# A change to a kernel

A Trainium2 kernel in Tile. Each change is traced through the code before it is run; then its result is given, and at the end why.

## The reference

~~~python
import jax, jax.numpy as jnp
from jax import lax
import numpy as np
D_MODEL = 1024
BATCH = 1
SEQ = 1024
DEPTH = 1
CHUNK = 64
EPS = 1e-6
N_BRANCH = 2
CONV_DIM = D_MODEL
CONV_WIDTH = 3
SSM_EXPAND = 2
D_SSM = SSM_EXPAND * D_MODEL
SSM_HEAD_DIM = 64
SSM_HEADS = D_SSM // SSM_HEAD_DIM
SSM_GROUPS = 8
SSM_STATE = 128
SSM_CONV_WIDTH = 4
SSM_CONV_DIM = D_SSM + 2 * SSM_GROUPS * SSM_STATE
DT_MIN = 1e-3
DT_MAX = 1e-1
D_FF = 4 * D_MODEL
N_MOD = 6
kernel_name = "hybrid_shortconv_ssd_gated_trunk"
def proj_sizes():
    return (N_BRANCH * D_MODEL,
            CONV_DIM, CONV_DIM, CONV_DIM,
            D_SSM,
            SSM_CONV_DIM,
            SSM_HEADS)
def rms_norm(x, w):
    xf = x.astype(jnp.float32)
    y = xf * lax.rsqrt(jnp.mean(xf * xf, axis=-1, keepdims=True) + EPS)
    return (y * w.astype(jnp.float32)).astype(x.dtype)
def causal_depthwise_conv(x, w):
    k = w.shape[0]
    return lax.conv_general_dilated(
        x, w[:, None, :].astype(x.dtype), window_strides=(1,), padding=((k - 1, 0),),
        dimension_numbers=('NWC', 'WIO', 'NWC'), feature_group_count=x.shape[-1])
def ssd_scan(x, a, b, c):
    bsz, seqlen, h, p = x.shape
    g, n = b.shape[-2:]
    r = h // g
    nc = seqlen // CHUNK
    def to_chunks(t):
        return jnp.moveaxis(t.reshape(bsz, nc, CHUNK, *t.shape[2:]), 1, 0)
    xs = (to_chunks(x.reshape(bsz, seqlen, g, r, p)),
          to_chunks(a.reshape(bsz, seqlen, g, r)),
          to_chunks(b), to_chunks(c))
    tril = jnp.tril(jnp.ones((CHUNK, CHUNK), dtype=bool))[None, :, :, None, None]
    def step(state, inp):
        xq, aq, bq, cq = inp
        a_cum = jnp.cumsum(aq, axis=1)
        seg = a_cum[:, :, None] - a_cum[:, None, :]
        decay = jnp.exp(jnp.where(tril, seg, -jnp.inf))
        scores = jnp.einsum('btgn,bsgn->btsg', cq, bq)
        y_diag = jnp.einsum('btsg,btsgr,bsgrp->btgrp', scores, decay, xq)
        y_off = jnp.einsum('btgn,bgrpn->btgrp', cq, state) * jnp.exp(a_cum)[..., None]
        to_end = jnp.exp(a_cum[:, -1:] - a_cum)
        new_state = (state * jnp.exp(a_cum[:, -1])[..., None, None]
                     + jnp.einsum('bsgn,bsgr,bsgrp->bgrpn', bq, to_end, xq))
        return new_state, y_diag + y_off
    state0 = jnp.zeros((bsz, g, r, p, n), jnp.float32)
    _, y = lax.scan(step, state0, xs)
    return jnp.moveaxis(y, 0, 1).reshape(bsz, seqlen, h, p)
def mixer_sublayer(u, w_in, conv_w, ssm_conv_w, ssm_conv_b, dt_bias, a_log, d_skip,
                   ssm_norm_w, w_conv_out, w_ssm_out, w_o):
    bsz, seqlen, _ = u.shape
    proj = u @ w_in
    split_at = [int(v) for v in np.cumsum(proj_sizes())[:-1]]
    gl, cb, cc, cx, z, xbc, dt = jnp.split(proj, split_at, axis=-1)
    y_conv = cb * causal_depthwise_conv(cc * cx, conv_w)
    p_conv = y_conv @ w_conv_out
    xbc = jax.nn.silu(causal_depthwise_conv(xbc, ssm_conv_w) + ssm_conv_b.astype(xbc.dtype))
    xbc = xbc.astype(jnp.float32)
    xs, bs, cs = jnp.split(xbc, [D_SSM, D_SSM + SSM_GROUPS * SSM_STATE], axis=-1)
    xs = xs.reshape(bsz, seqlen, SSM_HEADS, SSM_HEAD_DIM)
    bs = bs.reshape(bsz, seqlen, SSM_GROUPS, SSM_STATE)
    cs = cs.reshape(bsz, seqlen, SSM_GROUPS, SSM_STATE)
    dt = jax.nn.softplus(dt.astype(jnp.float32) + dt_bias.astype(jnp.float32))
    a = -jnp.exp(a_log.astype(jnp.float32))
    y = ssd_scan(xs * dt[..., None], dt * a, bs, cs)
    y = y + d_skip.astype(jnp.float32)[:, None] * xs
    y = y.reshape(bsz, seqlen, D_SSM) * jax.nn.silu(z.astype(jnp.float32))
    yg = y.reshape(bsz, seqlen, SSM_GROUPS, D_SSM // SSM_GROUPS)
    yg = yg * lax.rsqrt(jnp.mean(yg * yg, axis=-1, keepdims=True) + EPS)
    y = (yg.reshape(bsz, seqlen, D_SSM) * ssm_norm_w.astype(jnp.float32)).astype(u.dtype)
    p_ssm = y @ w_ssm_out
    g_conv, g_ssm = jnp.split(jax.nn.sigmoid(gl), 2, axis=-1)
    merged = g_conv * p_conv + g_ssm * p_ssm
    return merged @ w_o
def setup_inputs(seed: int = 0) -> dict:
    key = jax.random.key(seed)
    ks = jax.random.split(key, 24)
    d_proj = sum(proj_sizes())
    f32 = jnp.float32
    def nrm(k, shape, scale):
        return jax.random.normal(k, shape, f32) * scale
    dt0 = jnp.exp(jax.random.uniform(ks[10], (DEPTH, SSM_HEADS), f32,
                                     np.log(DT_MIN), np.log(DT_MAX)))
    dt_bias = dt0 + jnp.log(-jnp.expm1(-dt0))
    return {
        "x": nrm(ks[0], (BATCH, SEQ, D_MODEL), 1.0),
        "c": nrm(ks[1], (BATCH, D_MODEL), 1.0),
        "w_ada": nrm(ks[2], (DEPTH, D_MODEL, N_MOD * D_MODEL), 0.5 * D_MODEL ** -0.5),
        "b_ada": nrm(ks[3], (DEPTH, N_MOD * D_MODEL), 0.02),
        "ln1": 1.0 + nrm(ks[4], (DEPTH, D_MODEL), 0.1),
        "ln2": 1.0 + nrm(ks[5], (DEPTH, D_MODEL), 0.1),
        "w_in": nrm(ks[6], (DEPTH, D_MODEL, d_proj), D_MODEL ** -0.5),
        "conv_w": nrm(ks[7], (DEPTH, CONV_WIDTH, CONV_DIM), CONV_WIDTH ** -0.5),
        "ssm_conv_w": nrm(ks[8], (DEPTH, SSM_CONV_WIDTH, SSM_CONV_DIM), SSM_CONV_WIDTH ** -0.5),
        "ssm_conv_b": nrm(ks[9], (DEPTH, SSM_CONV_DIM), 0.01),
        "dt_bias": dt_bias,
        "a_log": jnp.log(jax.random.uniform(ks[11], (DEPTH, SSM_HEADS), f32, 1.0, 16.0)),
        "d_skip": 1.0 + nrm(ks[12], (DEPTH, SSM_HEADS), 0.1),
        "ssm_norm_w": 1.0 + nrm(ks[13], (DEPTH, D_SSM), 0.1),
        "w_conv_out": nrm(ks[14], (DEPTH, CONV_DIM, D_MODEL), CONV_DIM ** -0.5),
        "w_ssm_out": nrm(ks[15], (DEPTH, D_SSM, D_MODEL), D_SSM ** -0.5),
        "w_o": nrm(ks[16], (DEPTH, D_MODEL, D_MODEL), D_MODEL ** -0.5),
        "w_up": nrm(ks[17], (DEPTH, D_MODEL, D_FF), D_MODEL ** -0.5),
        "w_down": nrm(ks[18], (DEPTH, D_FF, D_MODEL), D_FF ** -0.5),
        "final_norm": 1.0 + nrm(ks[19], (D_MODEL,), 0.1),
    }
def reference(x, c, w_ada, b_ada, ln1, ln2, w_in, conv_w, ssm_conv_w, ssm_conv_b,
              dt_bias, a_log, d_skip, ssm_norm_w, w_conv_out, w_ssm_out, w_o,
              w_up, w_down, final_norm):
    bsz = x.shape[0]
    c_act = jax.nn.silu(c)
    for i in range(DEPTH):
        mod = (c_act @ w_ada[i] + b_ada[i]).reshape(bsz, N_MOD, D_MODEL)[:, :, None, :]
        shift1, scale1, gate1 = mod[:, 0], mod[:, 1], mod[:, 2]
        shift2, scale2, gate2 = mod[:, 3], mod[:, 4], mod[:, 5]
        u = rms_norm(x, ln1[i]) * (1.0 + scale1) + shift1
        mix = mixer_sublayer(u, w_in[i], conv_w[i], ssm_conv_w[i], ssm_conv_b[i], dt_bias[i],
                             a_log[i], d_skip[i], ssm_norm_w[i], w_conv_out[i],
                             w_ssm_out[i], w_o[i])
        x = x + gate1 * mix
        u2 = rms_norm(x, ln2[i]) * (1.0 + scale2) + shift2
        hid = jnp.square(jax.nn.relu(u2 @ w_up[i]))
        x = x + gate2 * (hid @ w_down[i])
    return rms_norm(x, final_norm)
_drawn_inputs = setup_inputs
def setup_inputs(seed=0):
    import zlib
    import numpy as np
    out = dict(_drawn_inputs(seed))
    spreads = {}
    factors = {'ssm_conv_b': 8.0, 'd_skip': 7.332, 'ssm_norm_w': 3.407}
    for name, (base, spread) in spreads.items():
        noise = np.random.default_rng([zlib.crc32(name.encode()), seed]).standard_normal(out[name].shape)
        drawn = base * np.exp(spread * noise) if base else spread * noise
        out[name] = __import__('jax').numpy.asarray(drawn.astype(out[name].dtype))
    for name, factor in factors.items():
        out[name] = (out[name] * factor).astype(out[name].dtype)
    return out
~~~

## The kernel

This version passes the check below. Parts that the changes do not touch are left out, as marked.

~~~python
import concourse.bass as bass
import concourse.tile as tile
from concourse import mybir
from concourse.masks import make_identity, make_upper_triangular
F32 = mybir.dt.float32
F32R = mybir.dt.float32r
I32 = mybir.dt.int32
AF = mybir.ActivationFunctionType
ALU = mybir.AluOpType
PSUM = bass.MemoryType.PSUM
DRAM = bass.MemoryType.DRAM
P = 128
T = 1024
H = 512
KT = 8
NH = 32
NG = 8
NC_ = 8
# ... lines 19 to 24 stand in the diff
SCW = CONVW + 24
SCB = SCW + 128
SNW = SCB + 32
BADA = SNW + 16
DSK = BADA + 48
NPAR = DSK + 16
def hybrid_trunk(tc, xT, par, hrows, crow, wada1, wada2, win, wdt, wco, wso, wo, wup, wdn, out):
    nc = tc.nc
    pe, act, dve, pool, sp = nc.tensor, nc.scalar, nc.vector, nc.gpsimd, nc.sync
    def tt(o, a, b, op, eng=dve):
        return eng.tensor_tensor(out=o, in0=a, in1=b, op=op)
    def stt(o, a, s, b, op0, op1):
        return dve.scalar_tensor_tensor(out=o, in0=a, scalar=s, in1=b, op0=op0, op1=op1)
    def tsc(o, a, s1, s2, op0, op1, eng=dve):
        return eng.tensor_scalar(out=o, in0=a, scalar1=s1, scalar2=s2, op0=op0, op1=op1)
    hs = [slice(0, H), slice(H, T)]
    cp = tc.alloc_tile_pool(name="const", bufs=1)
    wp = tc.alloc_tile_pool(name="weights", bufs=4)
    dp = tc.alloc_tile_pool(name="scratch", bufs=1, space=DRAM)
    cp2 = tc.alloc_tile_pool(name="const2", bufs=1, side="right")
    mm = tc.alloc_tile_pool(name="mm", bufs=4, space=PSUM)
    prm = cp.tile([P, NPAR], F32, name="prm")
    ident = cp.tile([P, P], F32, name="ident")
    tri = cp.tile([P, P], F32, name="tri")
    ones = cp.tile([P, P], F32, name="ones")
    onec = cp.tile([P, P], F32R, name="onec")
    mcol = cp.tile([P, 48], F32, name="mcol")
    s1c = cp.tile([P, 8], F32, name="s1c")
# ... lines 53 to 58 stand in the diff
    y_d = dp.tile([16, P, T], F32, name="y_d")
    ac_d = dp.tile([NH, T], F32, name="ac_d")
    ssq_d = dp.tile([NG, T], F32, name="ssq_d")
# ... lines 62 to 67 stand in the diff
        return raw
    def load_w(src, raw=None, eng=dve):
        if raw is None:
            raw = load_raw(src)
        hi = wp.tile([P, T], F32R, name="whi")
        act.copy(hi, raw)
        lo = wp.tile([P, T], F32R, name="wlo")
        tt(lo, raw, hi.bitcast(F32), ALU.subtract, eng=eng)
        return hi, lo
    def split(hi, lo, src):
        act.copy(hi, src)
        tt(lo, src, hi.bitcast(F32), ALU.subtract)
    def shift_split(hi, lo, src, col):
        act.activation(hi, src, AF.Identity, bias=col)
        stt(lo, src, col, hi.bitcast(F32), ALU.add, ALU.subtract)
    def mm3(outs, wh, wl, xh, xl, start, stop):
        for o, h_, l_ in zip(outs, xh, xl):
            pe.matmul(o, lhsT=wh, rhs=h_, start=start, stop=False)
            pe.matmul(o, lhsT=wh, rhs=l_, start=False, stop=False)
        for o, h_ in zip(outs, xh):
            pe.matmul(o, lhsT=wl, rhs=h_, start=False, stop=stop)
    def proj(w, xh, xl, nk=KT, base=0, halves=(0, 1), width=H):
        wh, wl = w
        ps = [mm.tile([P, H], F32, name="mm")[:, :width] for _ in halves]
        for k in range(nk):
            c0 = base + k * P
# ... lines 94 to 99 stand in the diff
        k1, k2 = hs
        def prod(o, w, i, x, first, last):
            for k in range(4):
                s_ = slice(i * H + k * P, i * H + k * P + P)
                for j, (l_, r_) in enumerate(((w[0], x[k][0]), (w[0], x[k][1]), (w[1], x[k][0]))):
                    pe.matmul(o, lhsT=l_[:, s_], rhs=r_, start=first and k == j == 0, stop=k == 3 and j == 2,
                              skip_group_check=True)
        def wsplit(src, n=T):
            hi = wp.tile([P, T], F32R, name="whi")[:, :n]
# ... lines 109 to 112 left out
        wa = wsplit(r0)
# ... lines 114 to 150 left out
        for _ in range(3):
# ... lines 152 to 155 left out
    class Stats:
        def __init__(self, tp, pp, eng, nsum, tag=0, width=H):
            self.tp, self.pp, self.eng, self.nsum, self.tag, self.w = tp, pp, eng, nsum, tag, width
            self.n = 0
        def cols(self, sq, first, last):
            if first:
                self.st = self.pp.tile([P, H], F32, name="st")
            for j in range(self.w // P):
                pe.matmul(self.st[:, j:j + 1], lhsT=sq[:, j * P:j * P + P], rhs=ones[:, 0:1],
                          start=first and j == 0, stop=last, skip_group_check=True)
        def add(self, src):
            n, self.n = self.n, self.n + 1
            acc = self.nsum and n == 0
            s_ = self.tp.tile([P, H], F32, name="sacc" if acc else f"ssq{self.tag}", bufs=2)[:, :self.w]
            act.activation(s_, src, AF.Square)
            if acc:
                self.acc = s_
            elif n < self.nsum:
                self.last_add = tt(self.acc, self.acc, s_, ALU.add, eng=self.eng)
                if n == self.nsum - 1:
                    self.cols(self.acc, True, n == 7)
            else:
                self.cols(s_, n == 0, n == 7)
            if n == 7:
                st = self.st
                nb = self.w // P
                r = rsqrt_eps(self.tp, st[:, 0:nb], 1.0 / T, [P, nb], "nst")
                dg = self.tp.tile([P, 4, P], F32, name="sdg", bufs=1)[:, 0:nb, :]
                self.dg = tt(dg, ident.unsqueeze(1).broadcast_to([P, nb, P]), r.unsqueeze(2).broadcast_to([P, nb, P]), ALU.mult)
                self.rb = self.pp.tile([P, H], F32, name="st")[:, :self.w]
                pe.matmul(self.rb, lhsT=ones, rhs=dg.rearrange("p j t -> p (j t)"), start=True, stop=True)
    up = tc.alloc_tile_pool(name="u", bufs=1, side="right")
    uh = [[up.tile([P, H], F32R, name=f"uh{k}{h}") for h in (0, 1)] for k in range(KT)]
    ul = [[up.tile([P, H], F32R, name=f"ul{k}{h}") for h in (0, 1)] for k in range(KT)]
# ... lines 190 to 360 stand in the diff
    def xbc_tile(win_i, ci, dst):
        ps = proj(load_w(win[win_i]), uh, ul)
        raw = p2t.tile([P, T + 3], F32, name="raw")
        pool.memset(raw[:, 0:3], 0.0)
# ... lines 365 to 378 stand in the diff
        b = gtile(g)
        xbc_tile(b + 0, 2 * g, xs[:, 0, :])
# ... lines 381 to 393 stand in the diff
            acb = p2.tile([P, 4, P], F32, name="acb")
            sp.dma_start(acb, ac_d[4 * g:4 * g + 4, cs].partition_broadcast(P))
            A = psA.tile([P, 512], F32, name="A")
            pe.matmul(A[:, 0:P], lhsT=bf[:, cs], rhs=cf[:, cs], start=True, stop=True)
            pe.transpose(A[:, 128:256], xs[:, 0, cs], ident)
            pe.transpose(A[:, 256:384], xs[:, 1, cs], ident)
            pe.transpose(A[:, 384:512], bf[:, cs], ident)
            smk = p2.tile([P, P], F32, name="smk")
            tt(smk, A[:, 0:P], tri, ALU.mult)
            xd = p2.tile([P, 4, 64], F32, name="xd")
            xq = A[:, 128:384].rearrange("p (r k) -> p r k", r=4)
            tt(xd, xq, dt_t[:, c, 4 * g:4 * g + 4].unsqueeze(2).broadcast_to([P, 4, 64]), ALU.mult)
            if c < NC_ - 1:
                bt = p2.tile([P, P], F32, name="bt")
                act.copy(bt, A[:, 384:512])
                xe = p2.tile([P, 4, 64], F32, name="xe")
                tt(xe, xq, de_t[:, c, 4 * g:4 * g + 4].unsqueeze(2).broadcast_to([P, 4, 64]), ALU.mult)
# ... lines 411 to 419 stand in the diff
                pe.matmul(Bk[o:o + 64, P * (r // 2):P * (r // 2) + P], lhsT=xd[:, r, :], rhs=seg[:, r, :],
                          start=True, stop=True, skip_group_check=True)
            ydv = Bk[:, 0:256].rearrange("p (q t) -> p q t", q=2)
            if c > 0:
                for q in (0, 1):
                    pe.matmul(Bk[:, 256 + P * q:256 + P * q + P],
                              lhsT=state[:, 2 * q:2 * q + 2, :].rearrange("p r k -> p (r k)"),
                              rhs=cf[:, cs], start=True, stop=True, skip_group_check=True)
# ... lines 428 to 433 left out
                src = t1
            else:
                src = ydv
# ... lines 437 to 439 left out
            if c < NC_ - 1:
                C = psC.tile([P, H], F32, name="C")[:, 0:256]
                pe.matmul(C, lhsT=bt, rhs=xe.rearrange("p r k -> p (r k)"), start=True, stop=True)
                ns = p2.tile([P, 4, 64], F32, name="state")
                cv = C.rearrange("p (r k) -> p r k", r=4)
                if c == 0:
                    dve.tensor_copy(ns, cv)
                else:
# ... lines 448 to 461 stand in the diff
            pe.matmul(ps, lhsT=onec, rhs=sql, start=False, stop=True)
            act.copy(row, ps[0:1, :])
            act.dma_start(ssq_d[g:g + 1, hs[h]], row)
    cur = proj_group(0)
    for g in range(NG):
        ssd_group(g, *cur)
        if g < NG - 1:
            cur = proj_group(g + 1)
    for p_ in (psC, psB, psA, p2t, p2, p2g[1], p2g[0]):
# ... lines 471 to 479 stand in the diff
        for h in (0, 1):
            act.copy(ccs[:, hs[h]], cps[h])
# ... lines 482 to 498 stand in the diff
    tsc(r, r, 0.5, None, ALU.mult, ALU.bypass)
    act.dma_start(rst_d.rearrange("g (c t) -> (g c) t", t=P), r)
    p3.release()
    d0.release()
    up.release()
    sl = tc.alloc_tile_pool(name="slots", bufs=17, side="right", reuse_waits="tile")
    p4 = tc.alloc_tile_pool(name="p4", bufs=2, side="right", reuse_waits="tile")
    at = [[None, None] for _ in range(8)]
# ... lines 507 to 509 left out
        ps = proj(load_w(wco[f]), ych, ycl)
# ... lines 511 to 514 left out
    for p_ in reversed(ycp):
# ... lines 516 to 518 left out
    yp = [tc.alloc_tile_pool(name=f"yp{i}", bufs=1, reuse_waits="tile") for i in range(7)]
# ... lines 520 to 524 left out
                rb_ = p4.tile([P, T], F32, name="rb")
# ... lines 526 to 547 left out
    for p_ in reversed(yp):
        p_.release()
    p4.release()
    xp = tc.alloc_tile_pool(name="x1", bufs=1, reuse_waits="tile")
    p6 = tc.alloc_tile_pool(name="p6", bufs=2, reuse_waits="tile")
    tp = tc.alloc_tile_pool(name="tops", bufs=1, side="right", reuse_waits="tile")
    pst = tc.alloc_tile_pool(name="pst", bufs=2, space=PSUM)
    x1 = [[None, None] for _ in range(8)]
    u2 = [[None, None] for _ in range(8)]
    for h in (0, 1):
        st = Stats(p6, pst, pool, 7)
        for f in range(8):
            x_ = xp.tile([P, H], F32, name=f"x{f}{h}")
# ... lines 561 to 566 left out
        for k in range(8):
            x_ = x1[k][h]
            stt(x_, x_, s2c[:, k:k + 1], st.rb, ALU.mult, ALU.mult)
            u2[k][h] = [sl.tile([P, H], F32R, name=f"s{h}") for _ in (0, 1)]
            shift_split(*u2[k][h], x_, mcol[:, 24 + k:25 + k])
    u2h, u2l = [[[u2[k][h][i] for h in (0, 1)] for k in range(8)] for i in (0, 1)]
    ws = [load_w(wup[i]) for i in range(4)]
    for h in (0, 1):
        for i in range(4):
            ps, = proj(ws[i], u2h, u2l, halves=(h,))
            r = p6.tile([P, H], F32, name="hid0", bufs=3)
# ... lines 578 to 603 stand in the diff
            act.activation(r, src, AF.Relu)
            act.activation(r, r, AF.Square)
        strassen_pair(pe_, wup[f], wup[f + 1], X, up_evac)
        for i in (0, 1):
            pool.dma_start(hid_d[f + i], hid[i])
    pe_.release()
    tp.release()
    sl.release()
    xp = tc.alloc_tile_pool(name="x2", bufs=1, reuse_waits="tile")
    p7 = tc.alloc_tile_pool(name="p7", bufs=2, reuse_waits="tile")
    x1 = [[xp.tile([P, H], F32, name=f"y{f}{h}") for h in (0, 1)] for f in range(8)]
# ... lines 615 to 623 stand in the diff
        hl = [[t[:, 1, hs[0]], t[:, 1, hs[1]]] for t in hid]
        if b < 7:
            for f in range(8):
                if f % 2 == 0:
                    w = load_w(wdn[b, f // 2])
                if b == 0:
                    for h in (0, 1):
                        sp.dma_start(x1[f][h], x1_d[f, :, hs[h]])
# ... lines 632 to 634 left out
        else:
            ws = [load_w(wdn[b, i]) for i in range(4)]
            for t0, tw, onpool in PARTS:
                h, o = t0 // H, t0 % H
                win_ = slice(o, o + tw)
                st = Stats(p7, pst, pool, 6, width=tw)
                xs_ = [x1[f][h][:, win_] for f in range(8)]
                for f in range(8):
# ... lines 643 to 645 left out
                    st.add(xs_[f])
                    if f in onpool:
                        act.mul(xs_[f], xs_[f], prm[:, FNORM + f:FNORM + f + 1])
                rbs_ = p7.tile([P, H], F32, name="ut")[:, :tw]
                act.copy(rbs_, st.rb)
                for f in range(8):
                    if f in onpool:
                        tt(xs_[f], xs_[f], rbs_, ALU.mult, eng=pool)
# ... lines 654 to 660 stand in the diff
    import concourse.bacc as bacc
    from concourse.bass_utils import run_bass_kernel_spmd
    a = {k: np.asarray(v) for k, v in inputs.items()}
    D = 1024
    def cols(v):
        v = np.asarray(v)
        return v.reshape(-1, P).T
    def tiles(w, kt=KT):
# ... lines 669 to 675 left out
    wada = a["w_ada"][0]
    bada = a["b_ada"][0]
    w_in = a["w_in"][0]
    par = np.concatenate([
# ... lines 680 to 702 left out
        "win": tiles(np.concatenate(order, axis=1)),
# ... lines 704 to 719 left out
~~~

## The check

Each version is built for the chip and then run in the instruction-level simulator with its race detector on. The run must end, and the outputs must be finite and agree with the reference within bounds. A version can fail by a data race, a semaphore race, a deadlock, NaN or inf, wrong values, a read of memory that it has not written, or a refusal by the build. The simulator fills memory that was never written with NaN and refuses most reads of bytes that still belong to an earlier tile. Tile gives a tile its slot at its first write; tiles of one tag take their slots in the order in which the code first writes them, while other ready work may be reordered; a deadlock over slots is found when the kernel is built. The race detector takes semaphore waits and drains, with what follows from them, as order. Queue order serves between TensorE's matmuls and transposes, except in the row-tile case below; on another engine it does not order a compute instruction's write after an earlier compute instruction's read, whatever the distance. It also counts as data races, when nothing orders them, two engines on one PSUM bank and 32-partition quadrant, reads included; two matmuls from different row tiles of one tiling mode into one bank and quadrant; and two Pool instructions in which different Q7 cores both read or both write the same 16 partitions, the cores being counted from each operand's start partition. A wait on an engine's compute instruction covers its earlier compute instructions. Most reads of SBUF or PSUM bytes last written under another tensor's name are refused, padding included.

## Change 1, to the kernel above

~~~diff
--- before.py
+++ after.py
@@ -19,6 +19,7 @@
 EPS = 1e-6
 RSQRT_SEED = 0x5F3759DF
 WARM = 3
+NYE = 4
 PARTS = ((0, 512, (1, 4, 6)), (512, 256, (1, 3, 4, 6)), (768, 256, (2, 5)))
 LN1, LN2, FNORM = 0, 8, 16
 CONVW = 24
@@ -53,6 +54,7 @@
     s2c = cp.tile([P, 8], F32, name="s2c")
     g1c = cp.tile([P, 8], F32, name="g1c")
     cp.tile([P, 24], F32, name="lpad")
+    dcs = cp2.tile([P, 64], F32, name="dc")
     rp = tc.alloc_tile_pool(name="rpad", bufs=1, side="right")
     rp.tile([P, 24], F32, name="rpad")
     gl_d = dp.tile([16, P, T], F32, name="gl_d")
@@ -62,6 +64,8 @@
     rst_d = dp.tile([NG, T], F32, name="rst_d")
     x1_d = dp.tile([8, P, T], F32, name="x1_d")
     hid_d = dp.tile([32, P, T], F32, name="hid_d")
+    z_d = dp.tile([16, P, T], F32, name="z_d")
+    yc_d = dp.tile([NYE, P, T], F32, name="yc_d")
     def load_raw(src):
         raw = wp.tile([P, T], F32, name="wraw", bufs=3)
         sp.dma_start(raw, src)
@@ -94,6 +98,15 @@
             mm3(ps, wh[:, c0:c0 + P], wl[:, c0:c0 + P], [xh[k][h] for h in halves], [xl[k][h] for h in halves],
                 k == 0, k == nk - 1)
         return ps
+    def gtile(g):
+        return 40 + 6 * g
+    def tops_of(x4, c2, dc):
+        t11, t12, t21, t22 = x4
+        tt(t11, t12, t11, ALU.subtract)
+        stt(t12, t22, dc, t12, ALU.add, ALU.subtract)
+        stt(t22, t22, c2, t11, ALU.add, ALU.subtract)
+        stt(t21, t21, c2, t22, ALU.add, ALU.subtract)
+        return t11, t22, t12, t21
     def strassen_pair(tp_, w0, w1, X, evac):
         a, b, c, d = [mm.tile([P, H], F32, name="mm") for _ in range(4)]
         r0, r1 = load_raw(w0), load_raw(w1)
@@ -190,171 +203,247 @@
     d0 = tc.alloc_tile_pool(name="dtc", bufs=1, side="right")
     dt_t = d0.tile([P, NC_, NH], F32, name="dt_t")
     de_t = d0.tile([P, NC_, NH], F32, name="de_t")
-    acum = d0.tile([P, NC_, NH], F32, name="acum")
+    nac = d0.tile([P, NC_, NH], F32, name="nac")
     edec = d0.tile([P, NC_, NH], F32, name="edec")
     hw = d0.tile([P, 128], F32, name="hw")
-    hb = d0.tile([P, 32], F32, name="hb")
-    with tc.tile_pool(name="p0", bufs=2) as p0, tc.tile_pool(name="p0x", bufs=1) as p0x, \
-            tc.tile_pool(name="ps0", bufs=2, space=PSUM) as ps0:
-        cb = p0x.tile([P, T], F32, name="cb")
-        ct = p0.tile([P, T], F32, name="ct", tag="glt")
-        dve.memset(ones, 1.0)
-        dve.tensor_copy(onec, ones)
-        make_identity(nc, ident)
-        make_upper_triangular(nc, tri, val=1.0, diag=True)
-        crw = p0.tile([1, T], F32, name="crw", tag="glt")
-        sp.dma_start(crw, crow)
-        sp.dma_start(prm, par)
+    hb = d0.tile([P, 64], F32, name="hb")[:, 0:32]
+    cbp = tc.alloc_tile_pool(name="cbp", bufs=1)
+    glp = tc.alloc_tile_pool(name="glp", bufs=2)
+    xk = {k: tc.alloc_tile_pool(name=f"xk{k}", bufs=1) for k in (3, 2, 1, 0)}
+    p0x = tc.alloc_tile_pool(name="p0x", bufs=1)
+    p0 = tc.alloc_tile_pool(name="p0", bufs=2)
+    ps0 = tc.alloc_tile_pool(name="ps0", bufs=2, space=PSUM)
+    cb = cbp.tile([P, T], F32, name="cb")
+    ct = glp.tile([P, T], F32, name="ct", tag="glt")
+    dve.memset(ones, 1.0)
+    dve.tensor_copy(onec, ones)
+    make_identity(nc, ident)
+    make_upper_triangular(nc, tri, val=1.0, diag=True)
+    crw = glp.tile([1, T], F32, name="crw", tag="glt")
+    sp.dma_start(crw, crow)
+    sp.dma_start(prm, par)
+    for h in (0, 1):
+        ps = mm.tile([P, H], F32, name="mm")
+        pe.matmul(ps, lhsT=ones[0:1, :], rhs=crw[:, hs[h]], start=True, stop=True)
+        act.activation(ct[:, hs[h]], ps, AF.Tanh, scale=0.5)
+        stt(cb[:, hs[h]], ct[:, hs[h]], 1.0, ps, ALU.add, ALU.mult)
+    xt = [[xk[k % 4].tile([P, H], F32, name=f"x{k}{h}") for h in (0, 1)] for k in range(KT)]
+    wa = {}
+    def load_ada(j):
+        for q in (1, 0):
+            wa[j, q] = p0.tile([P, T], F32, name="wada", bufs=4)
+            sp.dma_start(wa[j, q], wada1[j, :, q])
+    for h in (0, 1):
+        for k in range(KT):
+            sp.dma_start(xt[k][h], xT[k, :, hs[h]])
+    load_ada(0)
+    wps = mm.tile([P, H], F32, name="mm")
+    def gemv(w_, o, eng):
+        if eng is dve:
+            dve.tensor_tensor_reduce(out=w_, in0=w_, in1=cb, scale=0.5, scalar=prm[:, BADA + o:BADA + o + 1],
+                                     op0=ALU.mult, op1=ALU.add, accum_out=mcol[:, o:o + 1])
+        else:
+            tt(w_, w_, cb, ALU.mult, eng=pool)
+            ga = p0.tile([P, 1], F32, name="ga")
+            act.activation(w_, w_, AF.Copy, accum_out=ga)
+            stt(mcol[:, o:o + 1], ga, 0.5, prm[:, BADA + o:BADA + o + 1], ALU.mult, ALU.add)
+    rbs, sts = [], []
+    for h in (0, 1):
+        st = Stats(p0, ps0, pool if h else dve, 6 if h else 8, h)
+        for k in range(KT):
+            st.add(xt[k][h])
+        rb = p0x.tile([P, H], F32, name=f"rb{h}")
+        act.copy(rb, st.rb)
+        rbs.append(rb)
+        sts.append(st)
+        if h == 0:
+            for _ in range(WARM):
+                pe.matmul(wps, lhsT=ones, rhs=xt[0][0], start=True, stop=True)
+    ws = []
+    sps = [[None, None] for _ in range(4)]
+    for h in (0, 1):
+        for f in range(4):
+            pl, nm = (mm, "mm") if f < 2 else (ps0, ("sx", "st")[h])
+            sps[f][h] = pl.tile([P, H], F32, name=nm)
+    for j in range(KT):
+        if j:
+            load_ada(j)
+        if j in (0, 1):
+            for f in range(2):
+                ws.append(load_w(win[2 * j + f], eng=pool))
+        with tc.issue_after((sts[0].dg if j else sts[0].last_add).ins):
+            gemv(wa[j, 1], 8 + j, dve)
+        gemv(wa[j, 0], j, pool if j else dve)
+        stt(s1c[:, j:j + 1], mcol[:, 8 + j:9 + j], 1.0, prm[:, LN1 + j:LN1 + j + 1], ALU.add, ALU.mult)
         for h in (0, 1):
-            ps = mm.tile([P, H], F32, name="mm")
-            pe.matmul(ps, lhsT=ones[0:1, :], rhs=crw[:, hs[h]], start=True, stop=True)
-            act.activation(ct[:, hs[h]], ps, AF.Tanh, scale=0.5)
-            stt(cb[:, hs[h]], ct[:, hs[h]], 1.0, ps, ALU.add, ALU.mult)
-        xt = [[p0x.tile([P, H], F32, name=f"x{k}{h}") for h in (0, 1)] for k in range(KT)]
-        wa = {}
-        def load_ada(j):
-            for q in (1, 0):
-                wa[j, q] = p0.tile([P, T], F32, name="wada", bufs=4)
-                sp.dma_start(wa[j, q], wada1[j, :, q])
+            x_ = xt[j][h]
+            stt(x_, x_, s1c[:, j:j + 1], sts[0].rb if h == j == 0 else rbs[h], ALU.mult, ALU.mult)
+            shift_split(uh[j][h], ul[j][h], x_, mcol[:, j:j + 1])
+        if j == 0:
+            continue
+        for jj in ((0, 1) if j == 1 else (j,)):
+            for h in (0, 1):
+                for f in range(4):
+                    mm3([sps[f][h]], ws[f][0][:, jj * P:jj * P + P], ws[f][1][:, jj * P:jj * P + P],
+                        [uh[jj][h]], [ul[jj][h]], jj == 0, jj == KT - 1)
+    def gl_evac(f, ps):
+        t = glp.tile([P, T], F32, name="glt")
         for h in (0, 1):
-            for k in range(KT):
-                sp.dma_start(xt[k][h], xT[k, :, hs[h]])
-        load_ada(0)
-        wps = mm.tile([P, H], F32, name="mm")
-        def gemv(w_, o, eng):
-            if eng is dve:
-                dve.tensor_tensor_reduce(out=w_, in0=w_, in1=cb, scale=0.5, scalar=prm[:, BADA + o:BADA + o + 1],
-                                         op0=ALU.mult, op1=ALU.add, accum_out=mcol[:, o:o + 1])
-            else:
-                tt(w_, w_, cb, ALU.mult, eng=pool)
-                ga = p0.tile([P, 1], F32, name="ga")
-                act.activation(w_, w_, AF.Copy, accum_out=ga)
-                stt(mcol[:, o:o + 1], ga, 0.5, prm[:, BADA + o:BADA + o + 1], ALU.mult, ALU.add)
-        rbs, sts = [], []
-        for h in (0, 1):
-            st = Stats(p0, ps0, pool if h else dve, 6 if h else 8, h)
-            for k in range(KT):
-                st.add(xt[k][h])
-            rb = p0x.tile([P, H], F32, name=f"rb{h}")
-            act.copy(rb, st.rb)
-            rbs.append(rb)
-            sts.append(st)
-            if h == 0:
-                for _ in range(WARM):
-                    pe.matmul(wps, lhsT=ones, rhs=xt[0][0], start=True, stop=True)
-        ws = []
-        sps = [[None, None] for _ in range(4)]
-        for h in (0, 1):
-            for f in range(4):
-                pl, nm = (mm, "mm") if f < 2 else (ps0, ("sx", "st")[h])
-                sps[f][h] = pl.tile([P, H], F32, name=nm)
-        for j in range(KT):
-            if j:
-                load_ada(j)
-            if j in (0, 1):
-                for f in range(2):
-                    ws.append(load_w(win[2 * j + f], eng=pool))
-            with tc.issue_after((sts[0].dg if j else sts[0].last_add).ins):
-                gemv(wa[j, 1], 8 + j, dve)
-            gemv(wa[j, 0], j, pool if j else dve)
-            stt(s1c[:, j:j + 1], mcol[:, 8 + j:9 + j], 1.0, prm[:, LN1 + j:LN1 + j + 1], ALU.add, ALU.mult)
-            for h in (0, 1):
-                x_ = xt[j][h]
-                stt(x_, x_, s1c[:, j:j + 1], sts[0].rb if h == j == 0 else rbs[h], ALU.mult, ALU.mult)
-                shift_split(uh[j][h], ul[j][h], x_, mcol[:, j:j + 1])
-            if j == 0:
-                continue
-            for jj in ((0, 1) if j == 1 else (j,)):
-                for h in (0, 1):
-                    for f in range(4):
-                        mm3([sps[f][h]], ws[f][0][:, jj * P:jj * P + P], ws[f][1][:, jj * P:jj * P + P],
-                            [uh[jj][h]], [ul[jj][h]], jj == 0, jj == KT - 1)
-        def gl_evac(f, ps):
-            t = p0.tile([P, T], F32, name="glt")
-            for h in (0, 1):
-                act.activation(t[:, hs[h]], ps[h], AF.Tanh, scale=0.5)
-            act.dma_start(gl_d[f], t)
-        for f in range(4):
-            gl_evac(f, sps[f])
-        dtb = p0x.tile([P, NH], F32, name="dtb")
-        sp.dma_start(dtb, hrows[0].partition_broadcast(P))
-        alg = p0x.tile([P, NH], F32, name="alg")
-        sp.dma_start(alg, hrows[1].partition_broadcast(P))
-        wdr = p0x.tile([P, KT, NH], F32, name="wdr")
-        sp.dma_start(wdr, wdt)
-        wd = p0x.tile([P, KT, 2 * NH], F32R, name="wd")
-        act.copy(wd[:, :, 0:NH], wdr)
-        tt(wd[:, :, NH:2 * NH], wdr, wd[:, :, 0:NH].bitcast(F32), ALU.subtract)
-        dtT = p0x.tile([2 * NH, T], F32, name="dtT", tag="dact")
-        for h in (0, 1):
-            ps = ps0.tile([P, H], F32, name="st")
-            for k in range(KT):
-                pe.matmul(ps[:2 * NH], lhsT=wd[:, k, :], rhs=uh[k][h], start=k == 0, stop=False)
-                pe.matmul(ps[:2 * NH], lhsT=wd[:, k, :], rhs=ul[k][h], start=False, stop=k == KT - 1)
-            act.copy(dtT[:, hs[h]], ps[:2 * NH])
-        sel = p0x.tile([2 * NH, NH], F32, name="sel")
-        tt(sel, ident[:2 * NH, 0:NH], ident[:2 * NH, NH:2 * NH], ALU.add)
+            act.activation(t[:, hs[h]], ps[h], AF.Tanh, scale=0.5)
+        act.dma_start(gl_d[f], t)
+    for f in range(4):
+        gl_evac(f, sps[f])
+    p0.release()
+    p0x.release()
+    ws = [load_w(win[f]) for f in (4, 5)]
+    tks, X = [], {n: [] for n in ("11", "21", "22", "T1", "T2", "T3", "T4")}
+    dc1 = dcs[:, 8:12]
+    tt(dc1, mcol[:, 4:8], mcol[:, 0:4], ALU.subtract)
+    for k in range(4):
+        tks.append(tc.alloc_tile_pool(name=f"tk{k}", bufs=1, side="right", reuse_waits="tile"))
+        for i, t in zip((0, 1, 2, 3), tops_of(xt[k] + xt[k + 4], mcol[:, 4 + k:5 + k], dc1[:, k:k + 1])):
+            o = [tks[-1].tile([P, H], F32R, name=f"t{i}{j}") for j in (0, 1)]
+            split(*o, t)
+            X[f"T{i + 1}"].append(o)
+        X["11"].append([uh[k][0], ul[k][0]])
+        X["21"].append([uh[k + 4][0], ul[k + 4][0]])
+        X["22"].append([uh[k + 4][1], ul[k + 4][1]])
+        xk[k].release()
+    for f in (4, 5):
+        gl_evac(f, proj(ws[f - 4], uh, ul))
+    p0d = tc.alloc_tile_pool(name="p0d", bufs=1, reuse_waits="tile")
+    dtb = p0d.tile([P, NH], F32, name="dtb")
+    sp.dma_start(dtb, hrows[0].partition_broadcast(P))
+    alg = p0d.tile([P, NH], F32, name="alg")
+    sp.dma_start(alg, hrows[1].partition_broadcast(P))
+    wdr = p0d.tile([P, KT, NH], F32, name="wdr")
+    sp.dma_start(wdr, wdt)
+    wd = p0d.tile([P, KT, 2 * NH], F32R, name="wd")
+    act.copy(wd[:, :, 0:NH], wdr)
+    tt(wd[:, :, NH:2 * NH], wdr, wd[:, :, 0:NH].bitcast(F32), ALU.subtract)
+    dtT = p0d.tile([2 * NH, T], F32, name="dtT", tag="dact")
+    for h in (0, 1):
         ps = ps0.tile([P, H], F32, name="st")
-        for c in range(NC_):
-            pe.matmul(ps[:, c * NH:c * NH + NH], lhsT=dtT[:, c * P:c * P + P], rhs=sel, start=True, stop=True)
-        C2 = NC_ * NH
-        def sm(name):
-            return p0x.tile([P, C2], F32, name=name)
-        def as3(a):
-            return a.rearrange("p (c h) -> p c h", c=NC_)
-        v = sm("v")
-        tt(as3(v), as3(ps[:, :C2]), dtb.unsqueeze(1).broadcast_to([P, NC_, NH]), ALU.add)
-        ev = sm("ev")
-        act.activation(ev, v, AF.Abs)
-        act.activation(ev, ev, AF.Exp, scale=-1.0)
-        den = sm("den")
-        tsc(den, ev, 2.0, None, ALU.add, ALU.bypass)
-        dve.reciprocal(den, den)
-        tt(ev, ev, den, ALU.mult)
-        z2 = sm("z2")
-        tt(z2, ev, ev, ALU.mult)
-        tsc(den, z2, 2.0 / 19.0, 2.0 / 17.0, ALU.mult, ALU.add)
-        for n in (15, 13, 11, 9, 7, 5, 3, 1):
-            tt(den, den, z2, ALU.mult)
-            tsc(den, den, 2.0 / n, None, ALU.add, ALU.bypass)
-        tt(den, den, ev, ALU.mult)
-        dtf = dt_t.rearrange("p c h -> p (c h)")
-        stt(dtf, v, 0.0, den, ALU.max, ALU.add)
-        act.activation(alg, alg, AF.Exp)
-        stt(as3(z2), dt_t, -1.0, alg.unsqueeze(1).broadcast_to([P, NC_, NH]), ALU.mult, ALU.mult)
-        strict = p0x.tile([P, P], F32, name="strict")
-        tsc(strict, tri, -1.0, 1.0, ALU.mult, ALU.add)
+        for k in range(KT):
+            pe.matmul(ps[:2 * NH], lhsT=wd[:, k, :], rhs=uh[k][h], start=k == 0, stop=False)
+            pe.matmul(ps[:2 * NH], lhsT=wd[:, k, :], rhs=ul[k][h], start=False, stop=k == KT - 1)
+        act.copy(dtT[:, hs[h]], ps[:2 * NH])
+    sel = p0d.tile([2 * NH, NH], F32, name="sel")
+    tt(sel, ident[:2 * NH, 0:NH], ident[:2 * NH, NH:2 * NH], ALU.add)
+    ps = ps0.tile([P, H], F32, name="st")
+    for c in range(NC_):
+        pe.matmul(ps[:, c * NH:c * NH + NH], lhsT=dtT[:, c * P:c * P + P], rhs=sel, start=True, stop=True)
+    C2 = NC_ * NH
+    def sm(name):
+        return p0d.tile([P, C2], F32, name=name)
+    def as3(a):
+        return a.rearrange("p (c h) -> p c h", c=NC_)
+    v = sm("v")
+    tt(as3(v), as3(ps[:, :C2]), dtb.unsqueeze(1).broadcast_to([P, NC_, NH]), ALU.add)
+    ev = sm("ev")
+    act.activation(ev, v, AF.Abs)
+    act.activation(ev, ev, AF.Exp, scale=-1.0)
+    den = sm("den")
+    tsc(den, ev, 2.0, None, ALU.add, ALU.bypass)
+    dve.reciprocal(den, den)
+    tt(ev, ev, den, ALU.mult)
+    z2 = sm("z2")
+    tt(z2, ev, ev, ALU.mult)
+    tsc(den, z2, 2.0 / 19.0, 2.0 / 17.0, ALU.mult, ALU.add)
+    for n in (15, 13, 11, 9, 7, 5, 3, 1):
+        tt(den, den, z2, ALU.mult)
+        tsc(den, den, 2.0 / n, None, ALU.add, ALU.bypass)
+    tt(den, den, ev, ALU.mult)
+    dtf = dt_t.rearrange("p c h -> p (c h)")
+    stt(dtf, v, 0.0, den, ALU.max, ALU.add)
+    act.activation(alg, alg, AF.Exp)
+    stt(as3(z2), dt_t, -1.0, alg.unsqueeze(1).broadcast_to([P, NC_, NH]), ALU.mult, ALU.mult)
+    strict = p0d.tile([P, P], F32, name="strict")
+    tsc(strict, tri, -1.0, 1.0, ALU.mult, ALU.add)
+    ps = ps0.tile([P, H], F32, name="st")
+    pe.matmul(ps[:, :C2], lhsT=tri, rhs=z2, start=True, stop=True)
+    acum = p0d.tile([P, NC_, NH], F32, name="acum")
+    act.copy(acum.rearrange("p c h -> p (c h)"), ps[:, :C2])
+    act.mul(nac.rearrange("p c h -> p (c h)"), ps[:, :C2], -1.0)
+    ps = ps0.tile([P, H], F32, name="st")
+    pe.matmul(ps[:, :C2], lhsT=strict, rhs=z2, start=True, stop=True)
+    pe.matmul(ps[:, C2:2 * C2], lhsT=ones, rhs=z2, start=True, stop=True)
+    act.activation(v, ps[:, :C2], AF.Exp)
+    act.activation(edec.rearrange("p c h -> p (c h)"), ps[:, C2:2 * C2], AF.Exp)
+    tt(de_t.rearrange("p c h -> p (c h)"), dtf, v, ALU.mult)
+    acT = p0d.tile([NH, T], F32, name="acT", tag="dact")
+    for h in (0, 1):
         ps = ps0.tile([P, H], F32, name="st")
-        pe.matmul(ps[:, :C2], lhsT=tri, rhs=z2, start=True, stop=True)
-        act.copy(acum.rearrange("p c h -> p (c h)"), ps[:, :C2])
-        ps = ps0.tile([P, H], F32, name="st")
-        pe.matmul(ps[:, :C2], lhsT=strict, rhs=z2, start=True, stop=True)
-        pe.matmul(ps[:, C2:2 * C2], lhsT=ones, rhs=z2, start=True, stop=True)
-        act.activation(v, ps[:, :C2], AF.Exp)
-        act.activation(edec.rearrange("p c h -> p (c h)"), ps[:, C2:2 * C2], AF.Exp)
-        tt(de_t.rearrange("p c h -> p (c h)"), dtf, v, ALU.mult)
-        acT = p0x.tile([NH, T], F32, name="acT", tag="dact")
-        for h in (0, 1):
-            ps = ps0.tile([P, H], F32, name="st")
-            for c in range(4):
-                pe.transpose(ps[:NH, c * P:c * P + P], acum[:, 4 * h + c, :], ident)
-            act.copy(acT[:, hs[h]], ps[:NH])
-        act.dma_start(ac_d, acT)
-        tsc(hw, prm[:, SCW:SCW + 128], 0.5, None, ALU.mult, ALU.bypass)
-        tsc(hb, prm[:, SCB:SCB + 32], 0.5, None, ALU.mult, ALU.bypass)
-        for f in range(4, 16):
-            gl_evac(f, proj(load_w(win[f]), uh, ul))
-            for i in range(3 * (f - 4), min(3 * (f - 4) + 3, 32)):
-                w_ = p0.tile([P, T], F32, name="wada", bufs=4)
-                sp.dma_start(w_, wada2[i])
-                gemv(w_, 16 + i, dve)
-        stt(s2c, mcol[:, 32:40], 1.0, prm[:, LN2:LN2 + 8], ALU.add, ALU.mult)
-        tsc(g1c, mcol[:, 16:24], 0.5, None, ALU.mult, ALU.bypass)
-    def gtile(g):
-        return 40 + 6 * g
-    p2g = [tc.alloc_tile_pool(name=f"p2g{i}", bufs=1) for i in (0, 1)]
-    p2 = tc.alloc_tile_pool(name="p2", bufs=2)
-    p2t = tc.alloc_tile_pool(name="p2t", bufs=2)
+        for c in range(4):
+            pe.transpose(ps[:NH, c * P:c * P + P], acum[:, 4 * h + c, :], ident)
+        act.copy(acT[:, hs[h]], ps[:NH])
+    act.dma_start(ac_d, acT)
+    tsc(hw, prm[:, SCW:SCW + 128], 0.5, None, ALU.mult, ALU.bypass)
+    tsc(hb, prm[:, SCB:SCB + 32], 0.5, None, ALU.mult, ALU.bypass)
+    p0d.release()
+    ps0.release()
+    pe1 = tc.alloc_tile_pool(name="pe1", bufs=2, reuse_waits="tile")
+    gem = iter(range(32))
+    def gemvs(n):
+        for _, i in zip(range(n), gem):
+            w_ = pe1.tile([P, T + 32], F32, name="wv", bufs=1)[:, 0:T]
+            pool.dma_start(w_, wada2[i])
+            gemv(w_, 16 + i, dve)
+    for f in range(6, 16, 2):
+        ts_ = [glp.tile([P, T], F32, name="glt") for _ in (0, 1)]
+        def gl_ev(i, h, src):
+            act.activation(ts_[i][:, hs[h]], src, AF.Tanh, scale=0.5)
+        gemvs(3)
+        strassen_pair(pe1, win[f], win[f + 1], X, gl_ev)
+        for i in (0, 1):
+            act.dma_start(gl_d[f + i], ts_[i])
+    for g in range(NG):
+        ts_ = [glp.tile([P, T], F32, name="glt") for _ in (0, 1)]
+        def z_ev(i, h, src):
+            t = ts_[i][:, hs[h]]
+            act.activation(t, src, AF.Tanh, scale=0.5)
+            stt(t, t, 1.0, src, ALU.add, ALU.mult)
+        gemvs(3)
+        strassen_pair(pe1, win[gtile(g) + 4], win[gtile(g) + 5], X, z_ev)
+        for i in (0, 1):
+            act.dma_start(z_d[2 * g + i], ts_[i])
+    stt(s2c, mcol[:, 32:40], 1.0, prm[:, LN2:LN2 + 8], ALU.add, ALU.mult)
+    tsc(g1c, mcol[:, 16:24], 0.5, None, ALU.mult, ALU.bypass)
+    def taps(o, v, f):
+        w0 = CONVW + 3 * f
+        act.mul(o, v[:, 2:2 + T], prm[:, w0 + 2:w0 + 3])
+        for j in (1, 0):
+            stt(o, v[:, j:j + T], prm[:, w0 + j:w0 + j + 1], o, ALU.mult, ALU.add)
+    for f0 in range(0, NYE, 2):
+        ys_ = []
+        for f in (f0, f0 + 1):
+            y = glp.tile([P, T], F32, name="glt")
+            v = pe1.tile([P, T + 32], F32, name="wv", bufs=1)
+            pool.memset(v[:, 0:2], 0.0)
+            keep = {}
+            def v_ev(i, h, src):
+                if (i, h) == (1, 1):
+                    keep[0] = src
+                elif (i, h) == (0, 0):
+                    act.copy(y[:, hs[0]], src)
+                else:
+                    tt(v[:, 2 + H * h:2 + H * h + H], src, keep[0] if h else y[:, hs[0]], ALU.mult)
+            strassen_pair(pe1, win[17 + 3 * f], win[16 + 3 * f], X, v_ev)
+            taps(y, v, f)
+            ys_.append(y)
+        def y_ev(i, h, src):
+            tt(ys_[i][:, hs[h]], src, ys_[i][:, hs[h]], ALU.mult)
+        strassen_pair(pe1, win[18 + 3 * f0], win[21 + 3 * f0], X, y_ev)
+        for i in (0, 1):
+            act.dma_start(yc_d[f0 + i], ys_[i])
+    pe1.release()
+    for p_ in reversed(tks):
+        p_.release()
+    glp.release()
+    cbp.release()
+    p2g = [tc.alloc_tile_pool(name=f"p2g{i}", bufs=1, reuse_waits="tile") for i in (0, 1)]
+    p2 = tc.alloc_tile_pool(name="p2", bufs=2, reuse_waits="tile")
+    p2t = tc.alloc_tile_pool(name="p2t", bufs=2, reuse_waits="tile")
     psA = tc.alloc_tile_pool(name="psA", bufs=2, space=PSUM)
     psB = tc.alloc_tile_pool(name="psB", bufs=1, space=PSUM)
     psC = tc.alloc_tile_pool(name="psC", bufs=1, space=PSUM)
@@ -365,14 +454,14 @@
         for h in (0, 1):
             act.copy(raw[:, 3 + H * h:3 + H * h + H], ps[h])
         a = p2t.tile([P, T], F32, name="cacc")
-        tsc(a, raw[:, 3:3 + T], hw[:, 4 * ci + 3:4 * ci + 4], hb[:, ci:ci + 1], ALU.mult, ALU.add)
+        for h in (0, 1):
+            act.activation(a[:, hs[h]], ps[h], AF.Identity, bias=hb[:, ci:ci + 1], scale=hw[:, 4 * ci + 3:4 * ci + 4])
         for j in (2, 1, 0):
             stt(a, raw[:, j:j + T], hw[:, 4 * ci + j:4 * ci + j + 1], a, ALU.mult, ALU.add)
         act.activation(dst, a, AF.Tanh)
         stt(dst, dst, 1.0, a, ALU.add, ALU.mult)
     def proj_group(g):
         pg = p2g[g % 2]
-        zs = pg.tile([P, 2, T], F32, name="zs")
         xs = pg.tile([P, 2, T], F32, name="xs")
         bf = pg.tile([P, T], F32, name="bf")
         cf = pg.tile([P, T], F32, name="cf")
@@ -381,13 +470,8 @@
         xbc_tile(b + 1, 2 * g + 1, xs[:, 1, :])
         xbc_tile(b + 2, 16 + g, bf)
         xbc_tile(b + 3, 24 + g, cf)
-        for q in (0, 1):
-            ps = proj(load_w(win[b + 4 + q]), uh, ul)
-            for h in (0, 1):
-                act.activation(zs[:, q, hs[h]], ps[h], AF.Tanh, scale=0.5)
-                stt(zs[:, q, hs[h]], zs[:, q, hs[h]], 1.0, ps[h], ALU.add, ALU.mult)
-        return xs, bf, cf, zs
-    def ssd_group(g, xs, bf, cf, zs):
+        return xs, bf, cf
+    def ssd_group(g, xs, bf, cf):
         state = None
         for c in range(NC_):
             cs = slice(c * P, c * P + P)
@@ -411,9 +495,8 @@
             seg = p2.tile([P, 4, P], F32, name="seg")
             for r in range(4):
                 hd = 4 * g + r
-                tsc(seg[:, r, :], acb[:, r, :], acum[:, c, hd:hd + 1], 0.0, ALU.subtract, ALU.min)
-            act.activation(seg, seg, AF.Exp)
-            tt(seg, seg, smk.unsqueeze(1).broadcast_to([P, 4, P]), ALU.mult)
+                act.activation(seg[:, r, :], acb[:, r, :], AF.Exp, bias=nac[:, c, hd:hd + 1])
+            stt(seg, seg, 1.0, smk.unsqueeze(1).broadcast_to([P, 4, P]), ALU.min, ALU.mult)
             Bk = psB.tile([P, 512], F32, name="B")
             for r in range(4):
                 o = 64 * (r % 2)
@@ -448,14 +531,16 @@
                     tt(ns, state, edec[:, c, 4 * g:4 * g + 4].unsqueeze(2).broadcast_to([P, 4, 64]), ALU.mult)
                     tt(ns, cv, ns, ALU.add)
                 state = ns
+        zs = [p2.tile([P, T], F32, name="zs") for _ in (0, 1)]
         for q in (0, 1):
-            tt(xs[:, q, :], xs[:, q, :], zs[:, q, :], ALU.mult, eng=pool)
+            sp.dma_start(zs[q], z_d[2 * g + q])
+            tt(xs[:, q, :], xs[:, q, :], zs[q], ALU.mult, eng=pool)
             pool.dma_start(y_d[2 * g + q], xs[:, q, :])
-            act.activation(zs[:, q, :], xs[:, q, :], AF.Square)
-        tt(zs[:, 0, :], zs[:, 0, :], zs[:, 1, :], ALU.add, eng=pool)
+            act.activation(zs[q], xs[:, q, :], AF.Square)
+        tt(zs[0], zs[0], zs[1], ALU.add, eng=pool)
         for h in (0, 1):
             sqh, sql = [p2.tile([P, H], F32R, name=n, tag="seg") for n in ("sqh", "sql")]
-            split(sqh, sql, zs[:, 0, hs[h]])
+            split(sqh, sql, zs[0][:, hs[h]])
             row = p2.tile([1, H], F32, name="row", bufs=1)
             ps = psC.tile([P, H], F32, name="C")
             pe.matmul(ps, lhsT=onec, rhs=sqh, start=True, stop=False)
@@ -471,9 +556,15 @@
         p_.release()
     ycp = [tc.alloc_tile_pool(name=f"yc{f}", bufs=1, reuse_waits="tile") for f in range(8)]
     p3 = tc.alloc_tile_pool(name="p3", bufs=2, side="right", reuse_waits="tile")
-    ych, ycl = [], []
-    for f in range(8):
+    yc = {}
+    for f in [*range(NYE, 8), *range(NYE)]:
         ccs = p3.tile([P, T], F32, name="ccs")
+        yc[f] = [[ycp[f].tile([P, H], F32R, name=f"yc{f}{h}{i}") for i in (0, 1)] for h in (0, 1)]
+        if f < NYE:
+            sp.dma_start(ccs, yc_d[f])
+            for h in (0, 1):
+                split(*yc[f][h], ccs[:, hs[h]])
+            continue
         v = p3.tile([P, T + 2], F32, name="vv")
         pool.memset(v[:, 0:2], 0.0)
         cps = proj(load_w(win[16 + 3 * f]), uh, ul)
@@ -482,17 +573,12 @@
         xps = proj(load_w(win[17 + 3 * f]), uh, ul)
         for h in (0, 1):
             tt(v[:, 2 + H * h:2 + H * h + H], xps[h], ccs[:, hs[h]], ALU.mult)
-        w0 = CONVW + 3 * f
-        tsc(ccs, v[:, 2:2 + T], prm[:, w0 + 2:w0 + 3], None, ALU.mult, ALU.bypass)
-        for j in (1, 0):
-            stt(ccs, v[:, j:j + T], prm[:, w0 + j:w0 + j + 1], ccs, ALU.mult, ALU.add)
+        taps(ccs, v, f)
         bps = proj(load_w(win[18 + 3 * f]), uh, ul)
-        yc = [[ycp[f].tile([P, H], F32R, name=f"yc{f}{h}{i}") for i in (0, 1)] for h in (0, 1)]
         for h in (0, 1):
             tt(ccs[:, hs[h]], bps[h], ccs[:, hs[h]], ALU.mult)
-            split(yc[h][0], yc[h][1], ccs[:, hs[h]])
-        ych.append([yc[0][0], yc[1][0]])
-        ycl.append([yc[0][1], yc[1][1]])
+            split(*yc[f][h], ccs[:, hs[h]])
+    ych, ycl = [[[yc[f][h][i] for h in (0, 1)] for f in range(8)] for i in (0, 1)]
     sq = p3.tile([64, P], F32, name="sq", bufs=1)
     sp.dma_start(sq, ssq_d.rearrange("g (c t) -> (g c) t", t=P))
     r = rsqrt_eps(p3, sq, 1.0 / 1024.0, [64, P], "y")
@@ -578,26 +664,27 @@
             act.activation(r, ps, AF.Relu)
             act.activation(r, r, AF.Square)
             pool.dma_start(hid_d[i, :, hs[h]], r)
-    tops = [[], [], [], []]
-    dc = cp2.tile([P, 64], F32, name="dc")[:, 0:4]
-    tt(dc, mcol[:, 28:32], mcol[:, 24:28], ALU.subtract)
+    X = {n: [] for n in ("11", "21", "22", "T1", "T2", "T3", "T4")}
+    tt(dcs[:, 0:4], mcol[:, 28:32], mcol[:, 24:28], ALU.subtract)
     for k in range(4):
-        t11, t12, t21, t22 = x1[k] + x1[k + 4]
-        c2 = mcol[:, 28 + k:29 + k]
-        tt(t11, t12, t11, ALU.subtract)
-        stt(t12, t22, dc[:, k:k + 1], t12, ALU.add, ALU.subtract)
-        stt(t22, t22, c2, t11, ALU.add, ALU.subtract)
-        stt(t21, t21, c2, t22, ALU.add, ALU.subtract)
-        for i, t in enumerate((t11, t22, t12, t21)):
+        for i, t in enumerate(tops_of(x1[k] + x1[k + 4], mcol[:, 28 + k:29 + k], dcs[:, k:k + 1])):
             o = [(sl.tile([P, H], F32R, name="s1") if i == 3 else tp.tile([P, H], F32R, name=f"t{i}{k}{j}")) for j in (0, 1)]
             split(*o, t)
-            tops[i].append(o)
-    X = {"11": [u2[k][0] for k in range(4)], "21": [u2[k][0] for k in range(4, 8)],
-         "22": [u2[k][1] for k in range(4, 8)], "T1": tops[0], "T2": tops[1], "T3": tops[2], "T4": tops[3]}
+            X[f"T{i + 1}"].append(o)
+        X["11"].append(u2[k][0])
+        X["21"].append(u2[k + 4][0])
+        X["22"].append(u2[k + 4][1])
     p6.release()
     xp.release()
+    ph = tc.alloc_tile_pool(name="hids", bufs=2, reuse_waits="tile")
     pe_ = tc.alloc_tile_pool(name="up", bufs=2, reuse_waits="tile")
+    def load_hid(i):
+        hr = ph.tile([P, T], F32, name="hr")
+        pool.dma_start(hr, hid_d[i])
+        return hr
     for f in range(4, 32, 2):
+        if f == 30:
+            hrs = [load_hid(i) for i in range(2)]
         hid = [pe_.tile([P, T], F32, name="hid", bufs=3) for _ in (0, 1)]
         def up_evac(i, h, src):
             r = hid[i][:, hs[h]]
@@ -615,9 +702,11 @@
     for b in range(8):
         hid = []
         for i in range(4):
-            hr = p7.tile([P, T], F32, name="hr", bufs=3)
-            pool.dma_start(hr, hid_d[4 * b + i])
-            t = p7.tile([P, 2, T], F32R, name="hid", bufs=8)
+            hr = hrs.pop(0) if hrs else load_hid(4 * b + i)
+            if i < 2 and b % 2 == 0:
+                t = ph.tile([P, 2, T], F32R, name="hida")
+            else:
+                t = p7.tile([P, 2, T], F32R, name="hid", bufs=6)
             split(t[:, 0, :], t[:, 1, :], hr)
             hid.append(t)
         hh = [[t[:, 0, hs[0]], t[:, 0, hs[1]]] for t in hid]
@@ -654,7 +743,7 @@
                     else:
                         stt(xs_[f], xs_[f], prm[:, FNORM + f:FNORM + f + 1], st.rb, ALU.mult, ALU.mult)
                     (sp if f % 2 else act).dma_start(out[f, :, t0:t0 + tw], xs_[f])
-    for p_ in (pst, p7, xp, rp, cp2, mm, dp, wp, cp):
+    for p_ in (pst, p7, xp, ph, rp, cp2, mm, dp, wp, cp):
         p_.release()
 def kernel(**inputs):
     import numpy as np
~~~

### Trace

1. The hunks in order.
 - Constants: `NYE = 4`. `dcs` is [P,64] in cp2. `z_d` and `yc_d` are new DRAM tiles.
 - `gtile` is moved; `tops_of` is factored out of the later phase.
 - Setup: `acum` becomes `nac` in d0, `hb` is a slice of a [P,64] tile, and p0/p0x become explicit pools (cbp, glp, xk3..xk0, p0x, p0, ps0).
 - After the first four gl tiles come pools tk0..tk3 and the operand dict X, proj for f=4,5, the dt block in p0d, then Strassen pairs for gl 6..15, z, and conv tiles 0..3, with `gemvs` interleaved.
 - `xbc_tile`: first tap moves to ScalarE. `seg`: exp before min. `zs` is loaded from `z_d`.
 - Conv phase: f<4 is loaded from `yc_d`. The up phase uses `tops_of`. Pool `ph` holds `hr` and `hida`.

2. Pool stacks. Left: cp, wp, cbp, glp, xk3, xk2, xk1, xk0, p0x, p0. Releases: p0, p0x, then xk[0], xk[1], xk[2], xk[3] in the k loop, each the top. Then p0d opens and closes, pe1 opens and closes, then glp, cbp. Right: cp2, rp, up, d0, tk0..tk3, released by `reversed(tks)`. PSUM: mm, ps0, with `ps0.release()` before psA. The end list `(pst, p7, xp, ph, rp, cp2, ...)` matches ph under x2 under p7. All nest.

3. Space at p0d, in bytes per partition. Right: up 65536, d0 4·1024+512+256 = 4864, cp2 256, rp 96, tks 32·2048 = 65536; sum 136288. Left: cp 1152+4·2048/4 for ident, tri, ones, onec (512 each) plus 192+96+96.

4. Step 3's cp line is written clumsily: four [P,128] fp32 tiles are 2048 in all, so cp is 1152+2048+192+96+96 = 3584. wp is whi 16384 + wlo 16384 + wraw 12288 = 45056; cbp 4096; glp 8192. Left is 60928 and the base is 197216. Usable per the Trainium skill's SBUF page is about 208 KiB = 212992, leaving 15776. p0d: dtb, alg, sel 384; wdr 1024; wd 2048; dact 4096; v, ev, den, z2 4096; strict 512; acum 1024; sum 13184. It fits, by that figure with about 2.5 KiB left. pe1 has `wv` 1056·4 = 4224, by that figure leaving about 11,500 for the tiles of `strassen_pair`, whose allocations are left out. The up phase, with sl 69632 (tags s0, s1), tp 49152, ph 24576 and hid 12288, would by that figure leave about 8352 for the same tiles; that total cannot be finished.

5. Are the T operands right? x4 is (X11, X12, X21, X22) without shift. t11 = X12−X11 (the shift cancels); t12 = X22+dc−X12, with dc = shift(k+4)−shift(k) from `dc1`; t22 = X22+c2−t11; t21 = X21+c2−t22. c2 is `mcol[:, 4 + k]`, the shift of tile k+4. The return order (t11, t22, t12, t21) is the old enumeration. `dcs[:, 8:12]` and `dcs[:, 0:4]` are both written before use, under one name. For k=0 and k=3 the sources xt[k], xt[k+4] both lie in xk[k], released only after the splits are traced.

6. `gemvs(3)`: five gl pairs take 15, z pairs the other 17 of 32; `zip(range(n), gem)` stops on the range first, so no index is lost. The dve branch of `gemv` uses no p0 tile. mcol 16..47 are complete before `s2c`, `g1c`; cb lives until `cbp.release()`.

7. `wv`, bufs=1: gemv tiles write columns 0..T−1 and read the same; conv writes 0..1 by memset and 2..1025 by the two products. `taps` reads at most column 1025. No padding is read. Could the single slot deadlock? Each v is last read by `taps` before the next v's memset is traced, so the slot frees.

8. `v_ev` needs (0,0) before (1,0) and (1,1) before (0,1), and in h=1 multiplies `src` by `keep[0]`. The Trainium skill allows VectorE one PSUM input. The evacuation lines are left out; whether those sources lie in SBUF cannot be shown. The code treats (0,0) by a copy to SBUF and (1,1) by reference, a distinction suiting a PSUM source and an SBUF source. Left open, not a finding. glt has two slots: y for f0 and f0+1, both stored before the next pair.

9. Indices: w0 = win[17+3f] (cx) and w1 = win[16+3f] (cc), a symmetric product. The b pair is 18+3f0 and 21+3f0 = 18+3(f0+1). yc[f] is keyed by f and ych/ycl rebuilt over 0..7, so order 4..7,0..3 does not matter. z pairs store to z_d[2g+i] and are read at z_d[2g+q]; the gating expression is the former one.

10. `xbc_tile`: Identity with scale hw and bias hb on ps equals the old tap on raw[:, 3:]. Pointer scale and bias are legal on ScalarE, PSUM as source too.

11. `seg`: exp(acb−acum) without the clamp. Rows s>t have a positive exponent. With dt0 near 0.1 and a near 16 the sum over a 128-chunk passes 88, so exp reaches inf for some heads. Does inf survive? `stt(seg, seg, 1.0, smk, ALU.min, ALU.mult)` gives min(inf,1) = 1, then times smk, which `tri` made 0 there. So 1·0 = 0, no NaN. On kept entries exp ≤ 1 up to rounding, as before. Inf exists only in an intermediate; the stated requirement names the outputs. It is a risk if intermediate values are policed.

12. zs: two p2 tiles per group, first written by sp DMA, then Pool reads them, ScalarE overwrites with squares, Pool adds into zs[0], split reads zs[0]. All are Tile-tracked; the z_d read follows its write through the DRAM tile.

13. `ph`: at f=30 two `hr` tiles load hid_d[0], [1], stored long before. In b=0, `hrs.pop(0)` serves i=0,1, then loads wait for those splits. `hida` serves i<2 of even b, two slots per two trips. `hid` with six slots: b=0 uses 2, b=1 uses 4, b=2 waits on b=0's two, whose matmuls come earlier. No cycle.

14. Weighing: ordering, stacks, indices and the sum at p0d close. The riskiest new access is the unclamped exp in `seg`, closed for the outputs by the min-then-multiply line. What remains open is the hidden evacuation order in `strassen_pair` and the unfinishable space totals. The forecast is a pass, with the inf intermediate as the main doubt.

Verdict before the run: it passes the check (chance of passing: 73 in 100).

### Result

The version produced NaN or inf.

~~~text
NonfiniteError: dt.float32@acb_3953_set+256:[[512, 128], [1, 128]]_acted has 3695 nonfinite elements, 22.552490234375%
~~~

## Trying a fix

Step 11 found it: `act.activation(seg[:, r, :], acb[:, r, :], AF.Exp, bias=nac[...])` overflows above the diagonal. The message names `acb`; row step 512, offset 256 and run 128 match `r` = 2, with 3695 of 16384 results nonfinite. The clamp must precede the exponential.

~~~diff
--- before.py
+++ after.py
@@ -496,5 +496,6 @@
             for r in range(4):
                 hd = 4 * g + r
-                act.activation(seg[:, r, :], acb[:, r, :], AF.Exp, bias=nac[:, c, hd:hd + 1])
+                tsc(seg[:, r, :], acb[:, r, :], nac[:, c, hd:hd + 1], 0.0, ALU.add, ALU.min)
+            act.activation(seg, seg, AF.Exp)
             stt(seg, seg, 1.0, smk.unsqueeze(1).broadcast_to([P, 4, P]), ALU.min, ALU.mult)
             Bk = psB.tile([P, 512], F32, name="B")
~~~

Adding the negated sum and taking the minimum with 0 gives every exponent a value of at most 0, so the exponential stays finite. The kept entries are unchanged, and the later minimum with 1.0 is harmless. No tile or pool changes size. `nac` lives in `d0` past the groups. The main doubt is a second fault in the later phases, which the stop inside the first run through `ssd_group` would have hidden. Chance of passing: 86 in 100.

The patched version passed the check.

The run confirms that clamping before `AF.Exp` removes the nonfinite values and that the first stop hid no later fault that the check can see; it was not run on a chip. "Above the diagonal" is wrong: in `seg` the partition is s and the column is t, so the positive exponents have s > t and lie below the diagonal, where the upper triangular `tri` is 0. "The clamp must precede" is too strong as well: what must hold is that every exponent is small enough for a finite result, and the clamp is one way to get there. The patch gives up the move of the subtraction to ScalarE: `tsc` runs on VectorE again for each `r`, and the minimum with 1.0 is now redundant. "The first run through `ssd_group`" is a guess: the message names neither group nor chunk.

## Why change 1 failed

The deciding rule is the check's "A version can fail by a data race, a semaphore race, a deadlock, NaN or inf", applied here to an intermediate. Before the change, `tsc` took the minimum with 0.0 ahead of `AF.Exp`.

On a chip (not run) the failing version's `stt` would take min(inf, 1.0) = 1 and multiply by `smk`, which `tri` makes 0 there. By that arithmetic the outputs survive, so likely only the checker objects.

The trace in hindsight. Step 11 reached the line and the overflow, then closed it wrongly: "Inf exists only in an intermediate; the stated requirement names the outputs." The check asks for finite outputs, but it also lists "NaN or inf" among the failures without limiting it to outputs. Step 11's arithmetic for the later `stt` holds, but it answers whether the output is finite, not whether the activation's own result is. Step 14 repeated the error: it called the exp "closed for the outputs" and forecast a pass, although it named the inf intermediate as the main doubt.

The removed line with `ALU.subtract, ALU.min` showed before the run that the clamp used to precede `AF.Exp`, and the new lines put `ALU.min` after it.

The byte totals of steps 3 and 4 for the p0d phase recount correctly. The PSUM question left open in step 8 stands unchanged in the patched version, whose run ended without objection.

To carry over. When a change moves a clamp from before an exponential to after it, bound the exponent over all entries, masked ones included, and ask whether the check accepts inf in an intermediate, not only whether a later min and mask remove it.
